# A change to a kernel

A Trainium2 kernel in raw Bass. Each change is traced through the code before it is run; then its result is given, and at the end why.

## The inputs

From the reference program:

~~~python
D_MODEL = 1024
BATCH = 1
SEQ = 256
DEPTH = 2
HEAD_DIM = 64
A_Q_HEADS = 8
A_KV_HEADS = 2
A_GROUP = A_Q_HEADS // A_KV_HEADS
WINDOW = 128
BLOCK = 128
ROPE_THETA = 500000.0
ROPE_DIM = HEAD_DIM // 4
A_WIDTH = A_Q_HEADS * HEAD_DIM
KV_WIDTH = A_KV_HEADS * HEAD_DIM
B_GROUPS = 8
B_GROUP_DIM = 64
B_WIDTH = B_GROUPS * B_GROUP_DIM
CHUNK = 128
EVEN_IN_WIDTH = A_WIDTH + 2 * KV_WIDTH + 2 * B_WIDTH
EVEN_MIX_WIDTH = A_WIDTH + B_WIDTH
POOL_WINDOWS = (2, 4, 8, 16)
POOL_GROUPS = len(POOL_WINDOWS)
POOL_WIDTH = D_MODEL
POOL_GROUP_DIM = POOL_WIDTH // POOL_GROUPS
MEM_LEN = 256
X_HEADS = 4
X_HEAD_DIM = D_MODEL // X_HEADS
N_EXPERTS = 16
N_EXPERT_GROUPS = 4
EXPERTS_PER_GROUP = N_EXPERTS // N_EXPERT_GROUPS
TOP_K = 2
D_EXPERT = D_MODEL // 2
ALPHA = (2.0 * DEPTH) ** 0.25
BETA = (8.0 * DEPTH) ** -0.25
LN_EPS = 1e-5
GRID_W = 64
CTX_LEN = 256
N_MIXERS = 3
Q_BLOCK = 128
ROPE_BASE = 10000.0
NORM_EPS = 1e-6
DIFF_DH = 64
DIFF_HEADS = D_MODEL // (2 * DIFF_DH)
def setup_inputs(seed=0):
    out = dict(first_inputs(seed))
    for name, value in second_inputs(seed + 1).items():
        if name != "x":
            out[name + "_2"] = value
    return out
def setup_inputs(seed=0):
    import zlib
    import numpy as np
    out = dict(_drawn_inputs(seed))
    spreads = {}
    factors = {'l0_sinks': 8.0,
     'l0_sgu_ln_b': 5.392,
     'ada_b_2': 3.25,
     'norm1_g_2': 8.0,
     'norm2_g_2': 6.848,
     'diff_q_norm_2': 8.0,
     'diff_k_norm_2': 8.0,
     'diff_lambda_q1_2': 64.0,
     'diff_lambda_k1_2': 64.0,
     'diff_lambda_q2_2': 8.0,
     'diff_lambda_k2_2': 8.0,
     'diff_subln_2': 8.0,
     'gqa_q_norm_2': 8.0,
     'gqa_k_norm_2': 8.0}
    for name, (base, spread) in spreads.items():
        noise = np.random.default_rng([zlib.crc32(name.encode()), seed]).standard_normal(out[name].shape)
        drawn = base * np.exp(spread * noise) if base else spread * noise
        out[name] = jnp.asarray(drawn.astype(out[name].dtype))
    for name, factor in factors.items():
        out[name] = (out[name] * factor).astype(out[name].dtype)
    return out
~~~

## The kernel

This version passes the check below. Parts that the changes do not touch are left out, as marked.

~~~python
from contextlib import ExitStack
import math
import numpy as np
import concourse.bass as bass
from concourse import mybir
F32 = mybir.dt.float32
F32R = mybir.dt.float32r
I32 = mybir.dt.int32
ACT = mybir.ActivationFunctionType
ALU = mybir.AluOpType
AXX = mybir.AxisListType.X
P = 128
TOK = 256
NT = TOK // P
D = 1024
KC = D // P
TILE = 2048
RAW, RING = 4, 4
# ... lines 19 to 25 left out
TWO_PI = 2.0 * math.pi
PI_HI, PI_MID = 6.28125, float(np.float32(0.0019350051879882812))
# ... lines 28 to 37 stand in the diff
PAIR_TILES = 12
MOE_TILES = PAIRS * PAIR_TILES
# ... lines 40 to 50 left out
MOD_COLS_AT = 16
# ... lines 52 to 64 left out
    def get(self, name):
        return self.n.get(name, 0)
    def add(self, name, k=1):
        self.n[name] = self.get(name) + k
    def at(self, name, offset=0):
# ... lines 70 to 84 left out
def build(nc, A, out):
    ctx = ExitStack()
    with ctx:
        def sb(name, shape, dt=F32):
            return ctx.enter_context(nc.sbuf_tensor(name, shape, dt))
        def sem(name):
            return ctx.enter_context(nc.semaphore(name))
        def dram(name, shape):
            return nc.dram_tensor(name, shape, F32, kind="Internal").ap()
        raw = sb("raw", [P, RAW, TILE])
        w_hi = sb("w_hi", [P, RING, TILE], F32R)
        w_lo = sb("w_lo", [P, RING, TILE], F32R)
# ... lines 97 to 101 left out
        H = sb("H", [P, NT, 2048])
        KT = sb("KT", [P, KC, 512])
        V = sb("V", [P, 4, D])
        QT = sb("QT", [P, KC, TOK])
        PB = sb("PB", [P, 4, 512])
        PT = sb("PT", [P, 2, 4, TOK])
        PRM = sb("PRM", [P, 2, D])
        TAB = sb("TAB", [P, 512])
        ident = sb("ident", [P, P])
# ... lines 111 to 114 left out
        bc = sb("bc", [P, B_COLS])
        rw = sb("rw", [P, KC, N_EXP])
        rw_hi = sb("rw_hi", [P, KC, N_EXP], F32R)
        rw_lo = sb("rw_lo", [P, KC, N_EXP], F32R)
# ... lines 119 to 124 stand in the diff
        trig = sb("trig", [P, 4, NT, 8])
        lam = sb("lam", [P, 4])
        bn = sb("bn", [P, 2, 6])
        mv = sb("mv", [P, 2])
        ms = sb("ms", [P, 6])
        st = sb("st", [P, 8, 4])
        hs = sb("hs", [P, 3, 32])
        rt = sb("rt", [P, 12, NT, N_EXP])
        route = sb("route", [1, 1], I32)
        PS = ctx.enter_context(nc.psum_tensor("PS", [P, 8, 512], F32))
# ... lines 135 to 137 left out
        raw_landed = [sem(f"raw_landed{i}") for i in range(RAW)]
        hi_done = sem("hi_done")
        lo_done = sem("lo_done")
        tile_used = sem("tile_used")
        wb_full, wb_freed = sem("wb_full"), sem("wb_freed")
        y_freed = sem("y_freed")
        o_full = sem("o_full")
        t_full, t_freed = sem("t_full"), sem("t_freed")
        src_ready = sem("src_ready")
        hi_evac = sem("hi_evac")
        aff_ready = sem("aff_ready")
        stat_ready = sem("stat_ready")
        stat_done = sem("stat_done")
        max_ready, exp_done, p_ready = sem("max_ready"), sem("exp_done"), sem("p_ready")
        silu_done, he_f32, he_hi_done, he_ready = sem("silu_done"), sem("he_f32"), sem("he_hi_done"), sem("he_ready")
        dve_step = sem("dve_step")
        act_step = sem("act_step")
        colin_landed, setup_landed, x_landed, tab_landed, prm_landed = \
            sem("colin_landed"), sem("setup_landed"), sem("x_landed"), sem("tab_landed"), sem("prm_landed")
        prm_used = sem("prm_used")
# ... lines 158 to 163 stand in the diff
        moe_landed = [sem(f"moe_landed{i}") for i in range(MOE_RING)]
        expert_sems = ["used",
# ... lines 166 to 171 left out
        gs = [{name: sem(f"l{layer}_{name}") for name in expert_sems} for layer in range(2)]
        result_ready = sem("result_ready")
        out_done = sem("out_done")
        PBf = PB[:, :, :].rearrange("p a b -> p (a b)")
        KTf = KT[:, :, :].rearrange("p a b -> p (a b)")
        Vf = V[:, :, :].rearrange("p a b -> p (a b)")
        PTf = PT[:, :, :, :].rearrange("p a b c -> p (a b c)")
        PRMf = PRM[:, :, :].rearrange("p a b -> p (a b)")
        rtf = rt[:, :, :, :].rearrange("p a b c -> p (a b c)")
        mod_sums = [KTf[:, layer * 512:(layer + 1) * 512] for layer in range(2)]
        mod_staged = [QT[0:96, 0, 0:P], rtf[0:96, 0:P]]
# ... lines 183 to 188 stand in the diff
        moe_extra = [Hf[:, 0:TILE], Hf[:, TILE:2 * TILE], Vf[:, 0:TILE], Vf[:, TILE:2 * TILE]]
        xe = [KTf[:, j * D:(j + 1) * D].rearrange("p (k s) -> p k s", s=P) for j in range(2)]
        hid_t = KTf[:, 2048:2560].rearrange("p (j s) -> p j s", s=P)
        onehot = PBf[:, 0:256].rearrange("p (t e s) -> p t e s", t=NT, e=2)
# ... lines 193 to 212 left out
        def rowb(ap):
            return ap.partition_broadcast(P)
        prm_loads = []
        for part in (2, 5):
# ... lines 217 to 227 left out
        diff_in, diff_out = A["diff_w_in_2"][0], A["diff_w_out_2"][0]
        gqa_in, gqa_out = A["gqa_w_in_2"][0], A["gqa_w_out_2"][0]
        loads = [(cond_in[0:32, :], A["c_2"].rearrange("a (i r) -> (a i) r", r=32)),
                 (cond_in[32:64, :], A["c_ctx_2"].rearrange("(i r) -> i r", r=32)),
                 (ident[:, :], A["c_ident"]),
                 (colin[C_N1:C_N1 + 16, :], A["norm1_g_2"].rearrange("l (k p) -> (l k) p", p=P)),
                 (colin[C_N2:C_N2 + 16, :], A["norm2_g_2"].rearrange("l (k p) -> (l k) p", p=P)),
                 (colin[C_POOL:C_POOL + 8, :], A["l1_pool_scale"].rearrange("(k p) -> k p", p=P)),
# ... lines 236 to 246 stand in the diff
                 (bc[:, B_LAM + 192:B_LAM + 256], rowb(A["diff_lambda_k2_2"][0])),
                 (bc[:, B_INVF:B_INVF + 8], rowb(A["c_invf"])),
# ... lines 249 to 254 stand in the diff
                loads.append((mod_sums[layer][rows, :], bias[layer, n]))
        assert len(loads) == N_COLIN + N_SETUP
        block = ctx.enter_context(nc.Block())
        @block.sync
        def _(sp):
            c = Count()
            def load(pieces):
                n = c.get("tile")
                slot = n % RAW
                if n >= RAW:
                    sp.wait_ge(lo_done, c.lo(n - RAW))
                else:
                    sp.wait_ge(ada_used, 2 * MOD_TILES - RAW + n + 1)
# ... lines 268 to 270 left out
                for dst, src in pieces(raw[:, slot, :]):
                    sp.dma_start(dst, src).then_inc(raw_landed[slot], 16)
# ... lines 273 to 280 left out
            def cols256(w, n0):
                def pieces(t):
                    v = t.rearrange("p (k n) -> p k n", n=256)
                    s = w[:, n0:n0 + 256].rearrange("(k p) n -> p k n", p=P)
                    return [(v[:, 4 * j:4 * j + 4, :], s[:, 4 * j:4 * j + 4, :]) for j in range(2)]
                load(pieces)
# ... lines 287 to 356 left out
            def gemm(w, n0, n1):
                for n in range(n0, n1, 512):
                    cols512(w, n)
            def by256(w, n0, n1):
                for n in range(n0, n1, 256):
                    cols256(w, n)
            def modulation(layer, first, last):
                rows = ada[layer].rearrange("(i r) (g w) -> i (r g) w", r=32, g=4)
                for i in range(first, last):
                    a = layer * MOD_TILES + i
                    if a >= RAW:
                        sp.wait_ge(ada_used, a - RAW + 1)
                    sp.dma_start(raw[:, a % RAW, 0:MOD_COLS], rows[i]).then_inc(ada_landed[a % RAW], 16)
            modulation(0, 0, RAW)
            for dst, src in loads[N_COLIN:]:
                sp.dma_start(dst, src, allow_slow_non_contiguous=True).then_inc(setup_landed, 16)
# ... lines 373 to 382 stand in the diff
                    cols256(A["l0_w_in"], 1536)
                else:
                    gemm(A["l1_w_in"], 0, D)
# ... lines 386 to 388 left out
                gemm(A[f"l{layer}_w_out"], 0, D)
                by256(A[f"l{layer}_xkv"], 0, D)
                gemm(A[f"l{layer}_xkv"], D, 2 * D)
# ... lines 392 to 401 stand in the diff
            sp.wait_ge(result_ready, 1)
            sp.dma_start(out[0].rearrange("(t p) d -> p t d", p=P), X[:, :, :]).then_inc(out_done, 16)
# ... lines 404 to 407 left out
        def _(pool):
            c = Count()
# ... lines 410 to 417 stand in the diff
                    lo()
# ... lines 419 to 428 left out
        def _(pe):
            c = Count()
            def tile_wait():
                pe.wait_ge(lo_done, c.lo(c.get("tile")))
                slot = c.get("tile") % RING
                return w_hi[:, slot, :], w_lo[:, slot, :]
            def tile_end(ins):
                ins.then_inc(tile_used, 1)
                c.add("tile")
            def wb_wait():
                if c.get("wb") >= 4:
                    pe.wait_ge(wb_freed, c.at("wb", -3))
                bank = PS[:, 4 + c.get("wb") % 4, :]
                c.add("wb")
                return bank
# ... lines 444 to 453 left out
            def at_wait():
                pe.wait_ge(wb_freed, c.at("wb"))
            def transpose_src(n=1):
                c.add("src", n)
                pe.wait_ge(src_ready, c.get("src"))
# ... lines 459 to 469 left out
            def gemm(groups, width=512):
                for _ in range(groups):
                    pair = y_wait()
                    tiles = width * KC // TILE
                    for h in range(tiles):
                        hi, lo = tile_wait()
                        nk = KC // tiles
                        for kk in range(nk):
                            k = h * nk + kk
                            for t in range(NT):
                                ins = parts(PS[:, 2 * pair + t, 0:width],
                                            at_hi[:, k, t * P:(t + 1) * P], at_lo[:, k, t * P:(t + 1) * P],
                                            hi[:, kk * width:(kk + 1) * width], lo[:, kk * width:(kk + 1) * width],
                                            k == 0, k == KC - 1)
                        tile_end(ins)
            def gemm_t(tiles):
                for _ in range(tiles):
                    bank = wb_wait()
                    hi, lo = tile_wait()
                    for m in range(2):
                        for k in range(KC):
                            at = k * 256 + m * P
# ... lines 492 to 497 stand in the diff
                    bank = wb_wait()
# ... lines 499 to 562 left out
            def o_bank():
                pair = y_wait()
                return PS[:, 2 * pair, :]
            def to_cols(srcs):
                for at in range(0, len(srcs), 4):
                    bank = wb_wait()
                    for j, s in enumerate(srcs[at:at + 4]):
                        ins = pe.transpose(bank[:, j * P:(j + 1) * P], s, ident[:, :])
                    ins.then_inc(wb_full, 1)
            pe.wait_ge(colin_landed, 16 * N_COLIN)
            bank = wb_wait()
            pe.transpose(bank[:, 0:C_ROWS], colin[0:C_ROWS, :], ident[0:C_ROWS, 0:C_ROWS]).then_inc(wb_full, 1)
            bank = wb_wait()
            pe.transpose(bank[0:32, 0:64], cond_in[:, :], ident[0:64, 0:64]).then_inc(wb_full, 1)
            pe.wait_ge(act_step, 1)
            pe.wait_ge(wb_freed, 1)
            bank = wb_wait()
            pe.matmul(bank[:, 0:64], select[0:32, 0:P], cond[:, :], start=True, stop=True).then_inc(wb_full, 1)
            pe.wait_ge(wb_freed, 3)
            def mod_cols(layer):
                pe.wait_ge(mod_in, 32 * (layer + 1))
                bank = wb_wait()
                pe.transpose(bank[:, 0:96], mod_staged[layer], ident[0:96, 0:96]).then_inc(wb_full, 1)
            def modulation(layer, first, last):
                for i in range(first, last):
                    a = layer * MOD_TILES + i
                    pe.wait_ge(ada_landed[a % RAW], 16 * (a // RAW + 1))
                    for n in range(3):
                        ins = pe.matmul(PS[32 * n:32 * n + 8, layer, :], spread_c[:, i, :], raw[:, a % RAW, n * 512:(n + 1) * 512],
# ... lines 592 to 599 stand in the diff
                to_at(H, wait=path)
                if not path:
# ... lines 602 to 611 stand in the diff
                    return pe.matmul(bank[:, 0:nk], QT[r, h, t * P:(t + 1) * P], KT[r, h, 0:nk], start=True, stop=True)
                state = {}
# ... lines 614 to 622 left out
                if path:
                    pe.wait_ge(kv_in, 32)
                attention(16, 2, scores, lambda i: nk // P, pv)
                to_at(H)
# ... lines 627 to 641 stand in the diff
                gemm(2)
                to_at(X)
                gemm_t(4)
                def scores(i, _, bank):
# ... lines 646 to 664 left out
            def moe(layer):
# ... lines 666 to 679 left out
                upto, ones = TAB[:, 256:384], TAB[:, 383:384].to_broadcast([P, P])
# ... lines 681 to 687 left out
                pair = y_wait(2)
# ... lines 689 to 693 left out
            def expert_tiles(layer, at):
                tiles = []
# ... lines 696 to 699 left out
            def experts_gathered(layer, pair):
# ... lines 701 to 723 left out
                def rows_of(p, at, bank):
                    for h in range(2):
                        tiles = expert_tiles(layer, at + 2 * h)
# ... lines 727 to 836 left out
            for layer in range(2):
# ... lines 838 to 878 left out
                else:
# ... lines 880 to 882 left out
                    for j2 in range(4):
                        bank = wb_wait()
# ... lines 885 to 888 left out
                        ins.then_inc(wb_full, 1)
                    at_wait()
                    hi, lo = tile_wait()
                    for g in range(4):
                        bank = wb_wait()
# ... lines 894 to 899 left out
                    at_wait()
                gemm(2)
                cross(layer)
# ... lines 903 to 912 stand in the diff
            state = {}
# ... lines 914 to 927 left out
            pe.wait_ge(y_freed, c.get("y"))
# ... lines 929 to 932 left out
        def _(act):
# ... lines 934 to 945 left out
            def ahead(more=RING):
                while c.get("split") < min(c.get("tile") + more, c.get("limit")):
                    split()
            def tiles(n):
                for _ in range(n):
                    c.add("tile")
                    ahead()
            def full():
                ahead()
                c.add("full")
                act.wait_ge(wb_full, c.get("full"))
            def bank():
                b = PS[:, 4 + c.get("wb") % 4, :]
                c.add("wb")
                return b
# ... lines 961 to 976 left out
            def root(ap):
                stat()
                nc.scalar.activation(ap, ap, ACT.Sqrt).then_inc(stat_done, 1)
            def hi_of(dst, src):
                nc.scalar.activation(dst, src, ACT.Copy).then_inc(hi_evac, 1)
            def to_at(affine=None):
                for t in range(NT):
                    for h in range(2):
                        dst = at_hi[:, 4 * h:4 * h + 4, t * P:(t + 1) * P]
                        if affine is not None and h:
# ... lines 987 to 989 left out
                            for k in range(4):
                                ins = nc.scalar.activation(tmp[:, k, :], b[:, k, :], ACT.Identity, scale=affA[:, 4 + k:5 + k],
                                                           bias=affine[:, 4 + k:5 + k])
# ... lines 993 to 1006 left out
            def plain(n):
                c.add("full", n)
                c.add("wb", n)
# ... lines 1010 to 1039 left out
            def attention(n, s_groups, nk, kind, scale, o_at=None, evac=None, chunks=None):
# ... lines 1041 to 1056 left out
                def copy_t(i):
# ... lines 1058 to 1062 left out
                    if kind in ("cross", "gqa"):
                        h, t = divmod(i, 2)
                        dst = PT[:, h % 2, 0:k, t * P:(t + 1) * P]
                    else:
                        dst = PT[:, i % 2, 0:k, 0:P]
# ... lines 1068 to 1079 left out
            def experts_gathered(layer):
                g = gs[layer]
                def outputs(p):
                    act.wait_ge(g["used"], down_at(p) + 4)
                    nc.scalar.activation(o_parts[0].rearrange("p (m n) -> p m n", m=2), PS[:, 6:8, :], ACT.Identity,
                                         scale=st[:, p % 2, 0:1]).then_inc(g["o_hi"], 1)
# ... lines 1086 to 1116 left out
            def shifts(cnd, layer, norm):
                first = cnd * 48 + 24 * norm
# ... lines 1119 to 1127 left out
            for dst, src in loads[:N_COLIN]:
                act.dma_start(dst, src, allow_slow_non_contiguous=True).then_inc(colin_landed, 16)
            c.add("full", 2)
            act.wait_ge(wb_full, 2)
# ... lines 1132 to 1143 left out
            act.wait_ge(setup_landed, 16 * N_SETUP)
            hi_of(rw_hi[:, :, :], rw[:, :, :])
            rms()
            stat()
# ... lines 1148 to 1156 stand in the diff
                    act.dma_start(KT[:, :, 0:TOK], kd_d).then_inc(kv_in, 16)
                    act.dma_start(V[:, 0:2, :], vd_d).then_inc(kv_in, 16)
                    act.dma_start(TAB[:, 0:256].rearrange("p (t c) -> p t c", t=NT),
                                  A["c_ax64"].rearrange("(t p) c -> p t c", p=P)).then_inc(tab_landed, 16)
                    rms()
                to_at(shifts(1 - path, 0, 0))
                if not path:
                    mod_to_dram(1)
                    c.n["limit"] = MOE_AT[0]
# ... lines 1166 to 1176 stand in the diff
                    act.wait_ge(stat_ready, c.get("stat"))
                    act.dma_start(kd_d, KT[:, :, 0:TOK]).then_inc(kv_out, 16)
                    act.dma_start(vd_d, V[:, 0:2, :]).then_inc(kv_out, 16)
# ... lines 1180 to 1194 left out
            plain(1)
            rms()
# ... lines 1197 to 1205 stand in the diff
            act.dma_start(kg_d, KT[:, 0:2, 0:TOK]).then_inc(kv_out, 16)
            act.dma_start(vg_d, V[:, 0:2, 0:TOK]).then_inc(kv_out, 16)
            act.wait_ge(kv_out, 32)
            act.dma_start(TAB[:, :], A["c_masks"]).then_inc(tab_landed, 16)
# ... lines 1210 to 1287 left out
            act.dma_start(KT[:, 0:2, 0:TOK], kg_d).then_inc(kv_in, 16)
            act.dma_start(V[:, 0:2, 0:TOK], vg_d).then_inc(kv_in, 16)
            act.dma_start(TAB[:, :].rearrange("p (t c) -> p t c", t=NT),
                          A["c_ax128"].rearrange("(t p) c -> p t c", p=P)).then_inc(tab_landed, 16)
            rms()
# ... lines 1293 to 1302 stand in the diff
            tiles(4)
            rms()
# ... lines 1305 to 1309 left out
        def _(dve):
            c = Count()
            def D1(ins):
                ins.then_inc(dve_step, 1)
                c.add("step")
                dve.wait_ge(dve_step, c.get("step"))
            def freed(ins):
                ins.then_inc(wb_freed, 1)
                dve.wait_ge(wb_freed, c.at("wb"))
            def y_done(ins):
                ins.then_inc(y_freed, 1)
                c.add("y")
                dve.wait_ge(y_freed, c.get("y"))
            def full():
                c.add("full")
                dve.wait_ge(wb_full, c.get("full"))
            def bank():
                b = PS[:, 4 + c.get("wb") % 4, :]
                c.add("wb")
                return b
# ... lines 1330 to 1341 left out
            def ready(ins):
                ins.then_inc(src_ready, 1)
                c.add("src")
                dve.wait_ge(src_ready, c.get("src"))
            def tiles(n):
                c.add("tile", n)
                dve.wait_ge(tile_used, c.get("tile"))
            def ybank(pair, t):
                return PS[:, 2 * (pair % 2) + t, :]
            def to_at(A8=None, B8=None):
# ... lines 1352 to 1354 left out
                def scale(j):
# ... lines 1356 to 1406 left out
            def residual_add(per_pair):
                for p in range(2):
                    pair = c.get("y")
# ... lines 1410 to 1421 left out
            def residual_gate(per_pair, to_rms=True):
                prm_wait()
                order = [(p, t) for p in range(2) for t in range(NT)] if per_pair else [(p, t) for t in range(NT) for p in range(2)]
                first, gated_by, last_of_pair = c.get("y"), {}, {p: max(j for j, o in enumerate(order) if o[0] == p) for p in range(2)}
# ... lines 1426 to 1463 left out
            def affine_of(cnd, layer, norm):
                first = cnd * 48 + (0 if norm == 0 else 24)
# ... lines 1466 to 1469 left out
            def y_to(dsts, width=512, per=2):
                pair = c.get("y")
                tiles(per)
                for t in range(NT):
                    ins = dve.tensor_copy(dsts[t], ybank(pair, t)[:, 0:width])
                    if t == NT - 1:
                        ins.then_inc(y_freed, 1)
                    else:
                        ins.then_inc(dve_step, 1)
                        c.add("step")
                c.add("y")
            def settled():
                dve.wait_ge(dve_step, c.get("step"))
                dve.wait_ge(stat_ready, c.get("ask"))
                dve.wait_ge(y_freed, c.get("y"))
            def head_norm(n, dh, at, gain, signal=False, first=0, nt=NT):
                v = H[:, first:first + nt, at:at + n * dh].rearrange("p t (h d) -> p t h d", h=n)
                sq = PBf[:, 0:nt * n * dh].rearrange("p (t h d) -> p t h d", t=nt, h=n)
                stats = [hs[:, j, 0:nt * n].rearrange("p (t h) -> p t h", t=nt) for j in range(3)]
                D1(dve.tensor_tensor(sq, v, v, ALU.mult))
                D1(dve.tensor_reduce(stats[0], sq, AXX, ALU.add))
                ask(dve.tensor_scalar(stats[1], stats[0], 1.0 / dh, RMS_EPS, ALU.mult, ALU.add))
                done()
                D1(dve.reciprocal(stats[2], stats[1]))
                D1(dve.tensor_tensor(v, v, stats[2].unsqueeze(3).to_broadcast([P, nt, n, dh]), ALU.mult))
# ... lines 1495 to 1514 stand in the diff
                n = dst.shape[1] if len(dst.shape) == 3 else 1
                freed(dve.tensor_copy(dst, b[:, 0:n * P].rearrange("p (k t) -> p k t", k=n)))
            def gated(n_f):
                def gu():
                    dve.wait_ge(tile_used, c.at("tile", 1))
# ... lines 1520 to 1545 left out
            def attention(n, s_groups, nk, kind, scale, o_at, o_evac):
# ... lines 1547 to 1567 left out
                def norm(i):
# ... lines 1569 to 1586 left out
                    else:
                        dve.reciprocal(s[:, 3:4], s[:, 1:2]).then_inc(wb_freed, 1)
                        c.add("wbn")
                        dve.wait_ge(wb_freed, c.get("wbn"))
# ... lines 1591 to 1605 left out
            for small in (hs[:, :, :], mv[:, :], lam[:, :]):
                D1(dve.memset(small, 0.0))
            D1(dve.memset(ms[:, 4:5], RMS_EPS))
            dve.wait_ge(colin_landed, 16 * N_COLIN)
# ... lines 1610 to 1615 stand in the diff
            full()
            bank()
            full()
            rep_c = bank()[:, 0:64].rearrange("p (c i) -> p i c", c=2).unsqueeze(3).to_broadcast([P, MOD_TILES, 2, 4])
            own_g = select[:, P:P + 4].unsqueeze(1).unsqueeze(1).to_broadcast([P, MOD_TILES, 2, 4])
            dve.tensor_tensor(spread_c[:, :, :].rearrange("p i (c g) -> p i c g", c=2), rep_c, own_g, ALU.mult)\
                .then_inc(wb_freed, 2)
            dve.wait_ge(wb_freed, 3)
            dve.wait_ge(setup_landed, 16 * N_SETUP)
            def mod_cols(layer):
                full()
                freed(dve.tensor_copy(modcol[:, layer, :], bank()[:, 0:96]))
                dve.wait_ge(wb_freed, c.get("wb"))
            def lambda_column():
# ... lines 1630 to 1637 left out
                D1(dve.tensor_scalar(bc[:, B_SUB:B_SUB + 128], bc[:, B_SUB:B_SUB + 128], 1.0 - LAMBDA_INIT, None, ALU.mult))
            def mod_sum(layer):
                dve.wait_ge(ada_used, MOD_TILES * (layer + 1))
                for n in range(3):
# ... lines 1642 to 1647 stand in the diff
            hi_wait()
# ... lines 1649 to 1654 stand in the diff
                if path:
                    rms_to_h()
                to_at(a, b8)
                if path:
# ... lines 1659 to 1681 stand in the diff
                    c.add("o")
                    dve.wait_ge(o_full, c.get("o"))
                    t, h = divmod(i, 8)
                    y_done(dve.tensor_copy(H[:, t, (h // 4) * 512:(h // 4 + 1) * 512], ybank(c.get("y"), 0)))
                attention(16, 2, lambda i: nk, "diff", 64 ** -0.5, lambda i: i % 4 == 3, o_evac)
                dve.wait_ge(y_freed, c.get("y"))
# ... lines 1688 to 1696 left out
            diff(0)
            mod_cols(1)
# ... lines 1699 to 1720 stand in the diff
                for _ in range(NT):
                    ready(dve.tensor_copy(hs[:, 0, 0:1], hs[:, 0, 0:1]))
# ... lines 1723 to 1793 left out
            def experts_gathered(layer):
                g = gs[layer]
                def made(p):
                    shape = [P, NT, 2, SLOTS]
# ... lines 1798 to 1968 left out
            a, b8 = affine_of(0, 1, 0)
# ... lines 1970 to 1998 stand in the diff
            attention(16, 1, lambda i: 512, "gqa", 128 ** -0.5, lambda i: i % 4 == 3, o_evac)
# ... lines 2000 to 2005 left out
            dve.tensor_copy(hs[:, 0, 0:1], hs[:, 0, 0:1]).then_inc(result_ready, 1)
# ... lines 2007 to 2017 left out
def constants():
# ... lines 2019 to 2021 left out
    own = np.where(i[None, :] <= i[:, None], 0.0, -1e30)
# ... lines 2023 to 2033 left out
    row, cl = np.arange(TOK) // 64, np.arange(TOK) % 64
    for dh in (64, 128):
        half = dh // 2
# ... lines 2037 to 2054 left out
~~~

## The check

Each version is built for the chip and then run in the instruction-level simulator with its race detector on. The run must end, and the outputs must be finite and agree with the reference within bounds. A version can fail by a data race, a semaphore race, a deadlock, NaN or inf, wrong values, a read of memory that it has not written, or a refusal by the build. The simulator fills memory that was never written with NaN and refuses most reads of bytes that still belong to an earlier tile.

## Change 1, to the kernel above

~~~diff
--- before.py
+++ after.py
@@ -28,10 +28,10 @@
 PI_LO = TWO_PI - PI_HI - PI_MID
 ROUND = 12582912.0
 C_N1, C_N2, C_POOL, C_SGUB, C_ROWS = 0, 16, 32, 40, 48
-B_SINK, B_RBIAS, B_DQ, B_DK, B_SUB, B_GQ, B_GK, B_LAM, B_INVF, B_BEFORE, B_COLS = \
-    0, 8, 24, 88, 152, 280, 408, 536, 792, 800, 816
+B_SINK, B_RBIAS, B_SUB, B_LAM, B_INVF, B_BEFORE, B_COLS = 0, 8, 24, 152, 408, 416, 432
+G_DQ, G_DK, G_GQ, G_GK, G_COLS = 0, 1, 2, 3, 4
 N_COLIN = 7
-N_SETUP = 27
+N_SETUP = 29
 SLOTS = 64
 T_IOTA = 384
 PAIRS = N_EXP // 2
@@ -119,6 +119,10 @@
         cond_in = sb("cond_in", [64, 32])
         cond = sb("cond", [32, 64])
         select = sb("select", [P, P + 4])
+        gain_in = sb("gain_in", [G_COLS, P])
+        gains = sb("gains", [P, 2, G_COLS])
+        swap = [sb(f"swap{dh}", [P, P]) for dh in (64, 128)]
+        ones = [sb(f"ones{dh}", [P, P]) for dh in (64, 128)]
         spread_c = sb("spread_c", [P, MOD_TILES, 8])
         pos_i = sb("pos_i", [P, NT], I32)
         pos_f = sb("pos_f", [P, NT])
@@ -158,6 +162,7 @@
         ada_landed = [sem(f"ada_landed{i}") for i in range(RAW)]
         ada_used = sem("ada_used")
         mod_ready = sem("mod_ready")
+        head_copied, head_summed, head_root = sem("head_copied"), sem("head_summed"), sem("head_root")
         mod_out, mod_in = sem("mod_out"), sem("mod_in")
         kv_out, kv_in = sem("kv_out"), sem("kv_in")
         route_ready = sem("route_ready")
@@ -183,6 +188,12 @@
         QTf = QT[:, :, :].rearrange("p a b -> p (a b)")
         sgu_raw = KTf[:, 2048:3072].rearrange("p (g s) -> p g s", g=8)
         WT = QTf[:, 1024:2048].rearrange("p (g t) -> p g t", g=8)
+        head_squares = [PB[:, j, :] for j in range(2)]
+        head_rows = [PB[:, 2 + j, :] for j in range(2)]
+        head_rstd = [PTf[:, j * 512:(j + 1) * 512] for j in range(2)]
+        head_terms = [PTf[:, (2 + j) * 512:(3 + j) * 512] for j in range(2)]
+        def head_bank(j, what):
+            return PS[:, 2 * (j % 2) + what, :]
         silu_buf = PBf[:, 0:512].rearrange("p (s t) -> p s t", s=2)
         he_buf = PBf[:, 512:1024].rearrange("p (s t) -> p s t", s=2)
         Hf = H[:, :, :].rearrange("p a b -> p (a b)")
@@ -236,11 +247,7 @@
                  (colin[C_SGUB:C_SGUB + 8, :], A["l0_sgu_b"]),
                  (bc[:, B_SINK:B_SINK + 8], rowb(A["l0_sinks"])),
                  (bc[:, B_RBIAS:B_RBIAS + 16], rowb(A["router_bias"])),
-                 (bc[:, B_DQ:B_DQ + 64], rowb(A["diff_q_norm_2"][0])),
-                 (bc[:, B_DK:B_DK + 64], rowb(A["diff_k_norm_2"][0])),
                  (bc[:, B_SUB:B_SUB + 128], rowb(A["diff_subln_2"][0])),
-                 (bc[:, B_GQ:B_GQ + 128], rowb(A["gqa_q_norm_2"][0])),
-                 (bc[:, B_GK:B_GK + 128], rowb(A["gqa_k_norm_2"][0])),
                  (bc[:, B_LAM:B_LAM + 64], rowb(A["diff_lambda_q1_2"][0])),
                  (bc[:, B_LAM + 64:B_LAM + 128], rowb(A["diff_lambda_k1_2"][0])),
                  (bc[:, B_LAM + 128:B_LAM + 192], rowb(A["diff_lambda_q2_2"][0])),
@@ -249,6 +256,11 @@
                  (bc[:, B_BEFORE:B_BEFORE + 16], rowb(A["c_before"])),
                  (rw[:, :, :], A["router_w"].rearrange("(k p) n -> p k n", p=P)),
                  (pos_i[:, :], A["positions"][0].rearrange("(t p) -> p t", p=P))]
+        for row, gain in ((G_DQ, A["diff_q_norm_2"]), (G_DK, A["diff_k_norm_2"])):
+            for half in range(2):
+                loads.append((gain_in[row:row + 1, 64 * half:64 * half + 64], gain[0:1, :]))
+        for row, gain in ((G_GQ, A["gqa_q_norm_2"]), (G_GK, A["gqa_k_norm_2"])):
+            loads.append((gain_in[row:row + 1, :], gain[0:1, :]))
         bias = A["ada_b_2"].rearrange("l (g n w) -> l n g w", g=4, n=3)
         for layer in range(2):
             for _, n, rows in mod_parts:
@@ -373,10 +385,13 @@
             sp.dma_start(X[:, :, :], A["ctx_2"][0].rearrange("(t p) d -> p t d", p=P)).then_inc(x_landed, 16)
             modulation(0, RAW, MOD_TILES)
             modulation(1, 0, MOD_TILES)
-            gemm(diff_in, 0, 3 * D)
+            gemm(diff_in, 2 * D, 3 * D)
+            by256(diff_in, D, 2 * D)
+            by256(diff_in, 0, D)
             gemm(diff_out, 0, D)
             ffn(0)
-            gemm(gqa_in, D, D + 512)
+            cols256(gqa_in, D + 256)
+            cols256(gqa_in, D)
             for layer in range(2):
                 if layer == 0:
                     gemm(A["l0_w_in"], 0, 1536)
@@ -392,10 +407,14 @@
                 by256(A[f"l{layer}_xq"], 0, D)
                 gemm(A[f"l{layer}_xo"], 0, D)
                 moe(layer)
-            gemm(diff_in, 0, 3 * D)
+            gemm(diff_in, 2 * D, 3 * D)
+            by256(diff_in, D, 2 * D)
+            by256(diff_in, 0, D)
             gemm(diff_out, 0, D)
             ffn(0)
-            gemm(gqa_in, 0, D + 512)
+            cols256(gqa_in, D + 256)
+            cols256(gqa_in, D)
+            by256(gqa_in, 0, D)
             gemm(gqa_out, 0, D)
             ffn(1)
             assert c.get("tile") == TOTAL
@@ -410,8 +429,11 @@
             def lo():
                 n = c.get("tile")
                 pool.wait_ge(hi_done, c.at("tile", 1))
-                nc.gpsimd.tensor_tensor(w_lo[:, n % RING, :], raw[:, n % RAW, :],
-                                        w_hi[:, n % RING, :].bitcast(F32), ALU.subtract).then_inc(lo_done, 1)
+                for q in range(4):
+                    part = slice(q * 512, (q + 1) * 512)
+                    ins = nc.gpsimd.tensor_tensor(w_lo[:, n % RING, part], raw[:, n % RAW, part],
+                                                  w_hi[:, n % RING, part].bitcast(F32), ALU.subtract)
+                ins.then_inc(lo_done, 1)
                 c.add("tile")
             def lo_until(end, head=0):
                 for _ in range(head):
@@ -492,6 +514,31 @@
                             ins = parts(bank[:, m * TOK:(m + 1) * TOK], hi[:, at:at + P], lo[:, at:at + P],
                                         at_hi[:, k, :], at_lo[:, k, :], k == 0, k == KC - 1)
                     tile_end(ins)
+            def heads_t(tiles, wide, turned):
+                freed = c.get("wb")
+                pe.wait_ge(y_freed, c.get("y"))
+                def sums(j):
+                    c.add("head")
+                    pe.wait_ge(head_copied, c.get("head"))
+                    if j >= 2:
+                        pe.wait_ge(wb_freed, freed + j - 1)
+                    ins = pe.matmul(head_bank(j, 0), ones[wide][:, :], head_squares[j % 2], start=True, stop=True)
+                    if turned:
+                        ins = pe.matmul(head_bank(j, 1), swap[wide][:, :], head_rows[j % 2], start=True, stop=True)
+                    ins.then_inc(head_summed, 1)
+                for j in range(tiles):
+                    gemm_t(1)
+                    if j:
+                        sums(j - 1)
+                sums(tiles - 1)
+            def tables(wide):
+                transpose_src()
+                bank = wb_wait()
+                for j in range(4):
+                    src = TAB[:, j % 2 * 256 + j // 2 * P:j % 2 * 256 + j // 2 * P + P] if wide else PB[:, 0, j * P:(j + 1) * P]
+                    ins = pe.transpose(bank[:, j * P:(j + 1) * P], src, ident[:, :])
+                ins.then_inc(wb_full, 1)
+                at_wait()
             def gated(n_f):
                 pair = y_wait(2)
                 def gu():
@@ -592,8 +639,19 @@
                                         start=i == 0, stop=i == MOD_TILES - 1)
                     ins.then_inc(ada_used, 1)
             modulation(0, 0, MOD_TILES)
-            modulation(1, 0, MOD_COLS_AT)
+            modulation(1, 0, MOD_COLS_AT - 8)
+            pe.wait_ge(setup_landed, 16 * N_SETUP)
+            bank = wb_wait()
+            pe.transpose(bank[:, 0:G_COLS], gain_in[:, :], ident[0:G_COLS, 0:G_COLS]).then_inc(wb_full, 1)
+            gains_at = c.get("wb")
+            modulation(1, MOD_COLS_AT - 8, MOD_COLS_AT)
             mod_cols(0)
+            pe.wait_ge(wb_freed, gains_at)
+            bank = wb_wait()
+            for wide in range(2):
+                ins = pe.matmul(bank[:, 2 * wide:2 * wide + 2], swap[wide][:, :], gains[:, 0, 2 * wide:2 * wide + 2],
+                                start=True, stop=True)
+            ins.then_inc(wb_full, 1)
             modulation(1, MOD_COLS_AT, MOD_SOURCE_AT)
             def diff(path):
                 nk = TOK * (1 + path)
@@ -602,10 +660,10 @@
                     modulation(1, MOD_SOURCE_AT, MOD_TILES)
                     at_wait()
                     pe.wait_ge(mod_ready, 6)
-                gemm(6)
-                for t in range(NT):
-                    transpose_src()
-                    to_cols([H[:, t, j * P:(j + 1) * P] for j in range(16)])
+                gemm(2)
+                if path:
+                    tables(0)
+                heads_t(8, 0, path)
                 def scores(i, m, bank):
                     t, h = divmod(i, 8)
                     r = slice(64 * m, 64 * m + 64)
@@ -627,15 +685,12 @@
                 gemm(2)
                 to_at(H)
                 gated(F_FFN // P)
-            def gqa_kv_cols(t, first):
-                return [H[:, t, first + j * P:first + (j + 1) * P] for j in range(2)]
             diff(0)
             mod_cols(1)
             to_at(H)
-            gemm(1)
-            for t in range(NT):
-                transpose_src()
-                to_cols(gqa_kv_cols(t, 0))
+            gemm(1, 256)
+            heads_t(1, 1, False)
+            at_wait()
             def cross(layer):
                 to_at(H)
                 gemm_t(4)
@@ -903,10 +958,9 @@
                 moe(layer)
             diff(1)
             to_at(H)
-            gemm(3)
-            for t in range(NT):
-                transpose_src()
-                to_cols([H[:, t, j * P:(j + 1) * P] for j in range(10)])
+            gemm(1, 256)
+            tables(1)
+            heads_t(5, 1, True)
             def scores(i, _, bank):
                 h, t = divmod(i, 2)
                 return pe.matmul(bank, QT[:, h, t * P:(t + 1) * P], KT[:, h // 4, :], start=True, stop=True)
@@ -1148,9 +1202,31 @@
             nc.scalar.activation(lam[:, 0:2], lam[:, 0:2], ACT.Exp).then_inc(stat_done, 1)
             mod_to_dram(0)
             mod_from_dram(0)
-            plain(1)
-            def heads(n):
-                root(hs[:, 1, 0:NT * n])
+            plain(3)
+            def heads_t(n, wide, turned):
+                freed, first = c.get("wb"), c.get("head")
+                def rooted(j):
+                    act.wait_ge(head_summed, first + j + 1)
+                    if j >= 2:
+                        act.wait_ge(wb_freed, freed + j - 1)
+                    nc.scalar.activation(head_rstd[j % 2], head_bank(j, 0), ACT.Sqrt, scale=1.0 / (64, P)[wide],
+                                         bias=ms[:, 4:5]).then_inc(head_root, 1)
+                ahead()
+                for j in range(n):
+                    c.add("tile")
+                    act.wait_ge(tile_used, c.get("tile"))
+                    if j >= 2:
+                        act.wait_ge(head_summed, first + j - 1)
+                    b = bank()
+                    ins = nc.scalar.activation(head_squares[j % 2], b, ACT.Square)
+                    if turned:
+                        ins = nc.scalar.activation(head_rows[j % 2], b, ACT.Copy)
+                    ins.then_inc(head_copied, 1)
+                    if j:
+                        rooted(j - 1)
+                    ahead()
+                rooted(n - 1)
+                c.add("head", n)
             def diff(path):
                 nk = TOK * (1 + path)
                 if path:
@@ -1166,11 +1242,10 @@
                     ahead()
                     mod_from_dram(1)
                 prm()
-                for _ in range(4):
-                    tiles(2)
-                    heads(8)
                 tiles(4)
-                plain(8)
+                if path:
+                    plain(1)
+                heads_t(8, 0, path)
                 if not path:
                     ahead()
                     c.add("stat")
@@ -1197,9 +1272,8 @@
             to_at(shifts(1, 1, 0))
             act.dma_start(X[:, :, :], A["x"][0].rearrange("(t p) d -> p t d", p=P)).then_inc(x_landed, 16)
             c.add("y", 1)
-            tiles(2)
-            heads(2)
-            plain(NT)
+            tiles(1)
+            heads_t(1, 1, False)
             ahead()
             c.add("stat")
             act.wait_ge(stat_ready, c.get("stat"))
@@ -1293,10 +1367,9 @@
             to_at(shifts(0, 1, 0))
             c.add("y", 3)
             prm()
-            for n in range(3):
-                tiles(2)
-                heads((4, 4, 2)[n])
-            plain(3 * NT)
+            tiles(1)
+            plain(1)
+            heads_t(5, 1, True)
             attention(16, 1, lambda i: 512, "gqa", 128 ** -0.5, o_at=lambda i: i % 4 == 3, chunks=lambda i: 4,
                       evac=lambda i: (at_hi[:, 2 * (i // 4):2 * (i // 4) + 2, :], o_bank().rearrange("p (k q) -> p k q", k=2)))
             c.add("y", 2)
@@ -1495,20 +1568,41 @@
                 for t in range(nt):
                     g = bc[:, gain:gain + dh].unsqueeze(1).to_broadcast([P, n, dh])
                     (ready if signal else D1)(dve.tensor_tensor(v[:, t, :, :], v[:, t, :, :], g, ALU.mult))
-            def axial(n, dh, at, signal=False):
-                q = dh // 4
-                for t in range(NT):
-                    tab = TAB[:, 0:NT * 2 * dh].rearrange("p (t c) -> p t c", t=NT)[:, t, :]
-                    v = H[:, t, at:at + n * dh].rearrange("p (h d) -> p h d", h=n)
-                    v4 = H[:, t, at:at + n * dh].rearrange("p (h a b q) -> p h a b q", h=n, a=2, b=2)
-                    r4 = PBf[:, 0:n * dh].rearrange("p (h a b q) -> p h a b q", h=n, a=2, b=2)
-                    s4 = tab[:, dh:2 * dh].rearrange("p (a b q) -> p a b q", a=2, b=2)
-                    for b in range(2):
-                        D1(dve.tensor_tensor(r4[:, :, :, b, :], v4[:, :, :, 1 - b, :],
-                                             s4[:, :, b, :].unsqueeze(1).to_broadcast([P, n, 2, q]), ALU.mult))
-                    D1(dve.tensor_tensor(v, v, tab[:, 0:dh].unsqueeze(1).to_broadcast([P, n, dh]), ALU.mult))
-                    (ready if signal else D1)(dve.tensor_tensor(v, v, PBf[:, 0:n * dh].rearrange("p (h d) -> p h d", h=n),
-                                                                ALU.add))
+            def heads_t(dsts, gain, turned):
+                first = c.get("head")
+                for j, dst in enumerate(dsts):
+                    dve.wait_ge(head_root, first + j + 1)
+                    b = bank()
+                    at = (first - c.get("head_first") + j) % 2
+                    D1(dve.reciprocal(head_rstd[at], head_rstd[at]))
+                    rstd = head_rstd[at].rearrange("p (b t) -> p b t", b=2)
+                    if turned:
+                        shape = [P, 2, TOK]
+                        for part, src in ((0, b), (1, head_bank(at, 1))):
+                            D1(dve.scalar_tensor_tensor(head_terms[part].rearrange("p (b t) -> p b t", b=2),
+                                                        src.rearrange("p (b t) -> p b t", b=2), gains[:, part, gain:gain + 1],
+                                                        TAB[:, part * TOK:(part + 1) * TOK].unsqueeze(1).to_broadcast(shape),
+                                                        ALU.mult, ALU.mult))
+                        D1(dve.tensor_tensor(head_terms[0], head_terms[0], head_terms[1], ALU.add))
+                        dve.tensor_tensor(dst, head_terms[0].rearrange("p (b t) -> p b t", b=2), rstd, ALU.mult)\
+                            .then_inc(wb_freed, 1)
+                    else:
+                        dve.scalar_tensor_tensor(dst, b.rearrange("p (b t) -> p b t", b=2), gains[:, 0, gain:gain + 1], rstd,
+                                                 ALU.mult, ALU.mult).then_inc(wb_freed, 1)
+                c.add("head", len(dsts))
+                c.add("tile", len(dsts))
+                dve.wait_ge(wb_freed, c.get("wb"))
+            def tables(wide):
+                if wide:
+                    ready(dve.tensor_copy(hs[:, 0, 0:1], hs[:, 0, 0:1]))
+                else:
+                    for cs in range(2):
+                        src = TAB[:, 0:256].rearrange("p (t c d) -> p t c d", t=NT, c=2)[:, :, cs, :]
+                        (ready if cs else D1)(dve.tensor_copy(PB[:, 0, cs * 256:(cs + 1) * 256].rearrange("p (t m d) -> p t m d", t=NT, m=2),
+                                                              src.unsqueeze(2).to_broadcast([P, NT, 2, 64])))
+                full()
+                freed(dve.tensor_copy(TAB[:, :], bank()))
+                dve.wait_ge(wb_freed, c.get("wb"))
             def cols_out(dst):
                 full()
                 b = bank()
@@ -1610,6 +1704,16 @@
             D1(dve.tensor_copy(select[0:32, 0:P].rearrange("p (r g) -> p r g", g=4),
                                ident[0:32, 0:32].unsqueeze(2).to_broadcast([32, 32, 4])))
             D1(dve.tensor_reduce(select[:, P:P + 4], ident[:, :].rearrange("p (r g) -> p g r", g=4), AXX, ALU.add))
+            for wide in range(2):
+                quarter = (16, 32)[wide]
+                dst = swap[wide][:, :].rearrange("p (a b q) -> p a b q", b=2, q=quarter)
+                src = ident[:, :].rearrange("p (a b q) -> p a b q", b=2, q=quarter)
+                for b in range(2):
+                    D1(dve.tensor_copy(dst[:, :, b, :], src[:, :, 1 - b, :]))
+                D1(dve.memset(ones[wide][:, :], float(wide)))
+            for half in range(2):
+                own = slice(64 * half, 64 * half + 64)
+                D1(dve.memset(ones[0][own, own], 1.0))
             full()
             dve.wait_ge(act_step, 1)
             freed(dve.tensor_copy(col[:, :], bank()[:, 0:C_ROWS]))
@@ -1642,6 +1746,8 @@
                     rows = slice(32 * n, 32 * n + 8)
                     dve.tensor_tensor(mod_sums[layer][rows, :], mod_sums[layer][rows, :], PS[rows, layer, :], ALU.add)\
                         .then_inc(mod_ready, 1)
+            full()
+            freed(dve.tensor_copy(gains[:, 0, :], bank()[:, 0:G_COLS]))
             dve.wait_ge(x_landed, 16)
             rms_to_h()
             lambda_column()
@@ -1649,6 +1755,9 @@
             D1(lo_of(rw_lo[:, :, :], rw[:, :, :], rw_hi[:, :, :]))
             mod_sum(0)
             mod_cols(0)
+            full()
+            freed(dve.tensor_copy(gains[:, 1, :], bank()[:, 0:G_COLS]))
+            dve.wait_ge(wb_freed, c.get("wb"))
             def diff(path):
                 nk = TOK * (1 + path)
                 a, b8 = affine_of(1 - path, 0, 0)
@@ -1659,23 +1768,14 @@
                     dve.wait_ge(tab_landed, 16 * 7)
                 else:
                     mod_sum(1)
-                for n in range(4):
-                    y_to([H[:, t, n * 512:(n + 1) * 512] for t in range(NT)])
-                    settled()
-                    head_norm(8, 64, n * 512, (B_DQ, B_DK)[n // 2], signal=n == 3 and not path)
-                    if path:
-                        axial(8, 64, n * 512, signal=n == 3)
                 for n in range(2):
                     y_to([V[:, 2 * path + u, n * 512:(n + 1) * 512] for u in range(NT)])
                 settled()
-                for t in range(NT):
-                    for j in range(4):
-                        if j < 2:
-                            cols_out(QT[:, 4 * j:4 * j + 4, t * P:(t + 1) * P])
-                        else:
-                            k0 = path * TOK + t * P
-                            cols_out(KT[:, 4 * j - 8:4 * j - 4, k0:k0 + P])
-                dve.wait_ge(wb_freed, c.get("wb"))
+                if path:
+                    tables(0)
+                c.n["head_first"] = c.get("head")
+                heads_t([KT[:, 2 * j:2 * j + 2, path * TOK:(path + 1) * TOK] for j in range(4)], G_DK, path)
+                heads_t([QT[:, 2 * j:2 * j + 2, :] for j in range(4)], G_DQ, path)
                 if not path:
                     ask(dve.tensor_copy(hs[:, 0, 0:1], hs[:, 0, 0:1]))
                 def o_evac(i):
@@ -1699,22 +1799,10 @@
             a, b8 = affine_of(1, 1, 0)
             rms_to_h(asked=True)
             to_at(a, b8)
-            y_to_split = c.get("y")
-            tiles(2)
-            for t in range(NT):
-                D1(dve.tensor_copy(H[:, t, 0:256], ybank(y_to_split, t)[:, 0:256]))
-                ins = dve.tensor_copy(V[:, t, 0:256], ybank(y_to_split, t)[:, 256:512])
-                if t == NT - 1:
-                    ins.then_inc(y_freed, 1)
-                else:
-                    D1(ins)
-            c.add("y")
+            y_to([V[:, t, 0:256] for t in range(NT)], 256, 1)
             settled()
-            head_norm(2, P, 0, B_GK, signal=True)
-            for t in range(NT):
-                cols_out(KT[:, 0:2, t * P:(t + 1) * P])
-            dve.wait_ge(wb_freed, c.get("wb"))
-            dve.wait_ge(y_freed, c.get("y"))
+            c.n["head_first"] = c.get("head")
+            heads_t([KT[:, 0:2, 0:TOK]], G_GK, False)
             ask(dve.tensor_copy(hs[:, 0, 0:1], hs[:, 0, 0:1]))
             def cross(layer):
                 dve.wait_ge(x_landed, 16 * (3 + layer))
@@ -1970,29 +2058,12 @@
             rms_to_h(asked=True)
             to_at(a, b8)
             dve.wait_ge(tab_landed, 16 * 8)
-            for n in range(2):
-                y_to([H[:, t, n * 512:(n + 1) * 512] for t in range(NT)])
-                settled()
-                head_norm(4, P, n * 512, B_GQ)
-                axial(4, P, n * 512)
-            pair = c.get("y")
-            tiles(2)
-            for t in range(NT):
-                D1(dve.tensor_copy(H[:, t, D:D + 256], ybank(pair, t)[:, 0:256]))
-                ins = dve.tensor_copy(V[:, 2 + t, 0:256], ybank(pair, t)[:, 256:512])
-                if t == NT - 1:
-                    ins.then_inc(y_freed, 1)
-                else:
-                    D1(ins)
-            c.add("y")
+            y_to([V[:, 2 + t, 0:256] for t in range(NT)], 256, 1)
             settled()
-            head_norm(2, P, D, B_GK)
-            axial(2, P, D, signal=True)
-            for t in range(NT):
-                for j in range(2):
-                    cols_out(QT[:, 4 * j:4 * j + 4, t * P:(t + 1) * P])
-                cols_out(KT[:, 0:2, TOK + t * P:TOK + (t + 1) * P])
-            dve.wait_ge(wb_freed, c.get("wb"))
+            tables(1)
+            c.n["head_first"] = c.get("head")
+            heads_t([KT[:, 0:2, TOK:2 * TOK]], G_GK, True)
+            heads_t([QT[:, 2 * j:2 * j + 2, :] for j in range(4)], G_GQ, True)
             def o_evac(i):
                 j = i // 4
                 o_split(at_hi[:, 2 * j:2 * j + 2, :], at_lo[:, 2 * j:2 * j + 2, :], 2)
~~~

### Trace

1. The hunks in order.
 - Constants: `bc` columns are renumbered, the gain columns become `G_*`, and `N_SETUP` goes 27 to 29.
 - New SBUF: `gain_in` [4,128], `gains` [128,2,4], two `swap`, two `ones`. New semaphores: `head_copied`, `head_summed`, `head_root`.
 - Views: squares and rows in PB, rstd and terms in PTf, `head_bank` on banks 0-3.
 - Loads: four row broadcasts removed, six gain loads added.
 - SP: V columns first, then K, then Q, with 256-wide tiles.
 - Pool: `lo` in four pieces.
 - PE: `heads_t`, `tables`, gain transpose, gain swap matmul, new orders.
 - ACT: `heads_t`, `plain(3)`, new orders.
 - DVE: `heads_t`, `tables`, swap and ones build, two gains evacuations, new orders.

2. Load count. Four loads leave (DQ, DK, GQ, GK). G_DQ and G_DK add two each and G_GQ and G_GK one each, so six arrive. 27 - 4 + 6 = 29 matches `N_SETUP = 29` and the assert. The `bc` offsets: SINK 0-8, RBIAS 8-24, SUB 24-152, LAM 152-408, INVF 408-416, BEFORE 416-432; they tile exactly. `gain_in` is filled on all four rows and 128 columns.

3. Space per partition. New: `gain_in` 512 B, `gains` 32 B, four tables of 512 B, in all 2592 B; `bc` shrinks by 384 × 4 = 1536 B. Net growth is 1056 B. The total cannot be formed because lines 97-101 and 111-114 are left out.

4. Tile counts. Old diff: `gemm(diff_in, 0, 3*D)` is 6 groups of 512 columns, two tiles each, 12 tiles. New: 2 groups × 2 = 4, plus 4 + 4 by256 tiles, 12. Old GQA first part: one group, 2 tiles; new 1 + 1 = 2. Last: 3 groups, 6 tiles; new 1 + 1 + 4 = 6. TOTAL stays.
 PE agrees: `gemm(2)` uses 4 and `heads_t(8)` 8; `gemm(1, 256)` has tiles = 256·8/2048 = 1. ACT: `tiles(4)` plus 8; `tiles(1)` plus 1 or 5. DVE: `y_to` twice at per=2, then 4 + 4; `y_to(..., 256, 1)` then 1, or 1 + 4.
 Column order: diff K columns D..2D go with `heads_t(KT, G_DK)` first, Q second. In GQA, D+256 is V, D is K, then Q. These correspond.

5. Full and wb counts at startup. DVE order: `col` (bank 1 of the sequence), cond, spread, then `gains[:, 0, :]`, `mod_cols(0)`, `gains[:, 1, :]`. PE order: colin, cond, select matmul, gain transpose, mod_cols(0), swap matmul. These match. ACT's `plain(1)` becomes `plain(3)`, adding the two gain banks; ACT `plain` counts only. `c.add("full", 2)` earlier covers the first two, and the third lies in omitted lines as before.
 Is there a deadlock between PE and DVE here? PE's gain transpose comes after 8 of `modulation(1, ...)`; DVE waits `full()` before `x_landed` and `rms_to_h`. PE's wait is on `setup_landed`, issued by SP before the remaining ada loads. SP's loads need only `ada_used`, which PE has signalled for earlier tiles. It closes.

6. Freed before use. `gains_at = c.get("wb")` is 4, and `freed(...)` increments once per bank; spread's `then_inc(wb_freed, 2)` makes up for cond and itself. After the gains copy wb_freed is 4, so PE's swap matmul reads a written `gains[:, 0, :]`. Then `pe.wait_ge(wb_freed, gains_at)` closes the read.
 The swap tables are built with D1 before DVE's `full()`, hence before the `col` evacuation, so wb_freed ≥ 4 also orders them. `freed` at the top calls `dve.wait_ge(wb_freed, c.at("wb"))` whose exact value is in the left-out `at`; `wb_wait` uses `c.at("wb", -3)` before its add as a count of c-3, so `at(name, offset)` appears to be the count plus offset.
 On DVE, `freed(ins)` with `bank()` evaluated as argument first makes `wb` already incremented, so the wait is for this very copy.

7. Does `swap` turn columns correctly? `src[:, :, 1 - b, :]` with a = 128/(2·quarter): for wide 0, a=4, b=2, q=16, head 64 = two a-blocks of 32. The old axial split a head as (a 2, b 2, q dh/4 = 16), so partner blocks match. For wide 1, q=32, a=2. The swap is symmetric, so lhsT.T is itself. The sign of the sine is in the table, as `r = v[1-b] * s[b]` was; `TAB` part 1 has sine transposed. The gain of the partner is `gains[:, 1]` = swap·gain, matching v·gain before rotation. The new value is (v·g·cos + swap(v)·swap(g)·sin)·rstd, equal since rstd is per head.

8. Norm scale. `ones` wide 0 is block diagonal of 64, wide 1 all ones. ACT computes sqrt(sum/dh + eps), with `ms[:, 4:5]` = RMS_EPS, set by DVE memset D1 early. `(64, P)[wide]` is right. Fp32 matmul against plain `ones` and `head_squares` F32 is the same class of operand as `select`/`cond`. `ones` off-blocks are zeroed by `memset(float(wide))` = 0.0 and only the diagonals rewritten, D1 ordered.
 PE inside `moe` names a local `ones, upto`; in `moe` it is an unpack that makes a local variable, so `heads_t` still sees the list.

9. `ones[wide]` with `memset` on `ones[0][64:128, 64:128]`: start partition 64, legal.

10. Head ring hazards, j = 0, 1, 2, 7. PB parity buffers: ACT writes `head_squares[j%2]` for j≥2 after `head_summed >= first + j - 1`, meaning sums(j-2) is complete. Good for both squares and rows.
 `head_bank(j)` = banks 0,1 or 2,3. PE sums(j) waits `wb_freed >= freed + j - 1`, i.e. j-1 of DVE's evacuations in this call, so head j-2 is finished; ACT's root read of it preceded through head_root. Good.
 `head_rstd[j%2]`: ACT rooted(j) waits `wb_freed >= freed + j - 1`, same. Parity on DVE: `at = (first - head_first + j) % 2`: the Q call has first = head_first + 4 in diff, even, and head_first + 1 in GQA, so parity runs on through both calls. ACT's `head` counter and PE's count are cumulative and equal.
 ACT: `first + j + 1` for head_summed matches PE's single increment per j. PE's `head_copied` wait uses cumulative count after add.

11. Work banks. DVE reads bank b for the K/Q head in PS bank 4 + wb%4. PE `gemm_t` gets the bank with `wb_wait` ≥ count-3, and freed after DVE's last op. Is DVE's last op the last reader of b? In the turned path, b is read by the D1'd scalar_tensor_tensor before it, so yes.
 Also ACT reads the same bank as DVE; do they collide? ACT's Square and Copy of bank j precede `head_copied`, PE sums, `head_root`, then DVE. Ordered. ACT's Square and Copy share an engine, and the increment on the Copy alone covers Square only if completion order holds.

12. Is that single increment a race? PE reads both `head_squares` and `head_rows` after `head_copied`. The Trainium skill describes the ScalarE queue as strict FIFO. The kernel's existing form `y_to` puts a separate `dve_step` on the earlier copy, but `settled` waits on it for DVE's own sake; on PE, `to_at` in ACT uses `ins` of a loop of k activations with one increment, and the gated matmuls likewise. The same holds for Pool's four pieces with only the last incrementing.

13. Pool pieces. Four `tensor_tensor` with increment on the last alone. Core k handles partitions 16k..16k+15 of each in turn, and the semaphore fires when every core has finished the last; each core runs its share in order, so all four pieces are written. Pieces touch disjoint columns and no piece reads another's output. It closes.

14. Turned scalar_tensor_tensor: in0 PSUM, in1 `TAB` SBUF broadcast, scalar `gains` SBUF. One PSUM input. Then `tensor_tensor(dst, terms, rstd)` both SBUF starting at partition 0. In the unturned path, in0 is PSUM and rstd SBUF. Legal. Shapes are [128, 2, 256] throughout; `KT[:, 2j:2j+2, path*TOK:...]` is [128,2,256].

15. Head layout: `gemm_t` writes bank halves m = 0, 1 for 128 columns each, so tile j gives column blocks 2j, 2j+1, the old `KT[:, 4j..]` ordering. For wide 0 two heads share 128 partitions, matching scores' `r = slice(64*m, ...)`.

16. Banks 0-3 against y. PE `heads_t` waits `y_freed >= c.get("y")` before sums, so DVE's V copies from `gemm(2)` are complete. After heads_t a later user of pairs is attention's `o_bank`, through `y_wait`, which waits y_freed only, already met. Does PE write bank 0 or 2 there while DVE still reads `head_bank`? The pv bank needs P from ACT and DVE, and DVE reaches attention only after `dve.wait_ge(wb_freed, c.get("wb"))` in `heads_t`. In the first GQA part no attention follows, and there the added `at_wait()` blocks PE until DVE has finished. It closes.

17. Deadlock through the pipeline. PE runs `gemm_t(j)`, then `sums(j-1)`. sums(j-1) needs the ACT copy of j-1, which needs only tile_used j-1 and sums(j-3). ACT's `rooted(j-1)` needs sums(j-1), which PE reaches after tile j, already split by the `ahead()` of earlier trips. DVE head j needs root j, whose wait on wb_freed asks for heads up to j-2. No cycle for j = 0, 1, 2 or 7.

18. Same-engine reuse on DVE: `head_terms[0]` is read by the last op of head j, which has only `then_inc(wb_freed)`. Head j+1 rewrites it after `D1(reciprocal)`, a later DVE instruction whose completion is awaited; the strict FIFO queue puts the earlier read before it.

19. TAB. In diff(1), `tables(0)` reads TAB 0:256 after the `tab_landed` wait, stages [cos, sin] in PB[:, 0], and PE's transposes are awaited through `full()` before TAB is overwritten. ACT's later Square into PB[:, 0] follows tile_used, which PE raises after the `at_wait()`. For wide, j = 0..3 picks TAB offsets 0, 256, 128, 384: cos t0, cos t1, sin t0, sin t1, as DVE's `part*TOK` expects.

20. Removed waits. Each `ask` in `head_norm` pairs with a `root` in the dropped ACT `heads`, four and four in diff, one and one, three and three. src_ready: path 0 now 0 and 0, path 1 one and one, GQA 0/0 and 1/1. `y` falls from 6 to 2 and 3 to 1 on PE and DVE alike. ACT's `c.add("y", 3)` stays at 3 where there is one group now. Is it harmful? Pairs are chosen by parity (`pair % 2` in `ybank`) and 3 and 1 have the same parity; ACT's `o_bank` itself is left out.

21. KT aliasing. `mod_sums[1]` is KTf 512:1024, read by ACT's `mod_to_dram(1)`; K now lands in KT sooner. ACT runs `mod_from_dram(1)` before `heads_t`, and DVE's KT write needs `head_root` from ACT; the wait inside `mod_from_dram` is left out. Bank 0/1 modulation sums are guarded by `pe.wait_ge(mod_ready, 6)`.

22. ACT's absolute `wb` count now matters in `rooted`, where formerly only `wb % 4` is visible. Its startup additions are in left-out lines; nothing printed shows a mismatch.

23. Weighing. No printed line yields a fault. The riskiest new access is PE rewriting `head_bank(j)` and ACT rewriting `head_rstd[j % 2]`, closed by `wait_ge(wb_freed, freed + j - 1)`. Remaining doubt lies in ACT's absolute `wb` count and in the KT reuse of step 21. The forecast is a pass.

Verdict before the run: it passes the check (chance of passing: 72 in 100).

### Result

The version passed the check. It also gave the right result on a Trainium2 chip.

## Why change 1 passed

A near version failed with a data race:

~~~text
PsumBankConflict: PSUM bank conflict (core 0): DVE READ(PS) and the earlier PE WRITE(PS) both use PSUM bank 0, partitions 0-31, and nothing orders them: the earlier instruction is PE instruction #823 and engine DVE is only synchronized with PE instructions through #815.
Prior Instruction I-2965 :  PE Matmult out=[dt.float32@PS_set:[[4096, 128], [1, 512]]] in=[dt.float32r@w_lo_set+512:[[8192, 128], [1, 512]], dt.float32r@at_hi_set+256:[[2048, 128], [1, 128]]] start_tensor_calc=False stop_tensor_calc=False tile_size=(128, 128) tile_position=(0, 0) 
[cut]
~~~

From that version to this one:

~~~diff
--- before.py
+++ after.py
@@ -1591,4 +1591,5 @@
                                                  ALU.mult, ALU.mult).then_inc(wb_freed, 1)
                 c.add("head", len(dsts))
+                c.add("tile", len(dsts))
                 dve.wait_ge(wb_freed, c.get("wb"))
             def tables(wide):
~~~

In the printed lines DVE learns that a GEMM group is finished from waits on `tile_used` at its own count, such as `dve.wait_ge(tile_used, c.get("tile"))` in `tiles`, so its count must include every weight tile that PE signals on `tile_used`. The new `heads_t` on DVE never calls `tiles`; it follows `head_root`. The line `c.add("tile", len(dsts))` therefore has to count its tiles.

In diff(0), counted from its start, `y_to` gives DVE 2 + 2 = 4 and the two `heads_t` calls add 4 + 4, making 12, as on PE. If its reader, in left-out lines, waits through `tiles(2)`, the first two-tile output group then waits for 14. Without the line the wait is for 6, which PE passed during its own `heads_t`.

The near version differs only in that line. Its message shows a DVE read of PSUM bank 0 against a PE matmul, 512 columns wide, with `w_lo_set+512` and `at_hi_set+256` (k = 1, t = 0 of a group), and DVE synchronised with PE only through #815 while #823 writes. That is a read of an unfinished group, likely the output projection after attention; the message does not name the DVE instruction.

The rule comes from the code's counting and the message. The Trainium skill adds that two engines on one bank and quadrant must be ordered.

The trace in hindsight. The forecast was right. Step 4 decided it: its DVE tally of "4 + 4" and "1, or 1 + 4" is the count the near version lacked. It did not quote the line or say what a lagging count would do, and step 23 named the rstd and bank rings as riskiest instead.

Step 17 is false in "needs only tile_used j-1 and sums(j-3)": ACT issues `rooted(j - 3)` before the copy of head j-1, so `wb_freed` for heads up to j-5 is needed too. No cycle follows. Step 1's "with 256-wide tiles" is false for the V columns of diff: `gemm(diff_in, 2 * D, 3 * D)` still loads them 512 wide, as step 4 counts.

Step 12's appeals to `to_at` and the gated matmuls, step 6's reading of `at`, step 16's "which waits y_freed only" of `y_wait`, step 21's wait in `mod_from_dram` and step 22's start count rest on left-out lines. The pass settles, for the checker, the doubts on ACT's `wb` count, the KT reuse and the unchanged `c.add("y", 3)`.

To carry over. When a consumer stops calling the helper that both counts and waits on a shared semaphore, check that its replacement still advances that engine's count by every tile the producer uses, and work out the next absolute wait with numbers.
